# A change to a kernel

A Trainium2 kernel in raw Bass for eight cores. Each change is traced through the code before it is run; then its result is given, and at the end why.

## The inputs

From the reference program:

~~~python
D_MODEL = 1024
BATCH = 8
SEQ = 4096
DEPTH = 1
CONV_CH = D_MODEL // 2
CONV_K = 31
POOL_CH = D_MODEL // 2
POOL_WINDOWS = (2, 4, 8, 16)
N_POOL_GROUPS = len(POOL_WINDOWS)
POOL_GROUP_CH = POOL_CH // N_POOL_GROUPS
POOL_GROUP_OUT = D_MODEL // N_POOL_GROUPS
N_BRANCH = 2
COL_A_VAL = CONV_CH
COL_A_GATE = 2 * CONV_CH
COL_POOL = 2 * CONV_CH + POOL_CH
COL_GATE_A = COL_POOL + D_MODEL
IN_COLS = COL_POOL + N_BRANCH * D_MODEL
D_FF = ((8 * D_MODEL // 3 + 127) // 128) * 128
FFN_K = 3
ALPHA = (2.0 * DEPTH) ** 0.25
BETA = (8.0 * DEPTH) ** -0.25
LN_EPS = 1e-5
N_MOD = 6
def setup_inputs(seed: int = 0) -> dict:
    key = jax.random.key(seed)
    ks = jax.random.split(key, 24)
    f32 = jnp.float32
    L = DEPTH
    def nrm(k, shape, scale):
        return jax.random.normal(k, shape, f32) * scale
    def gain(k, shape):
        return 1.0 + 0.05 * jax.random.normal(k, shape, f32)
    return {
        "x": jax.random.normal(ks[0], (BATCH, SEQ, D_MODEL), f32),
        "c": jax.random.normal(ks[1], (BATCH, D_MODEL), f32),
        "w_ada": nrm(ks[2], (L, D_MODEL, N_MOD * D_MODEL), 0.5 * D_MODEL ** -0.5),
        "b_ada": nrm(ks[3], (L, N_MOD * D_MODEL), 0.02),
        "w_in": nrm(ks[4], (L, D_MODEL, IN_COLS), D_MODEL ** -0.5),
        "w_dw_a": nrm(ks[5], (L, CONV_K, CONV_CH), CONV_K ** -0.5),
        "b_dw_a": nrm(ks[6], (L, CONV_CH), 0.02),
        "ln_a_g": gain(ks[7], (L, CONV_CH)),
        "ln_a_b": nrm(ks[8], (L, CONV_CH), 0.02),
        "w_pw_a": nrm(ks[9], (L, CONV_CH, D_MODEL), BETA * CONV_CH ** -0.5),
        "w_pool": nrm(ks[10], (L, N_POOL_GROUPS, POOL_GROUP_CH, POOL_GROUP_OUT), BETA * POOL_GROUP_CH ** -0.5),
        "pool_scale": gain(ks[11], (L, D_MODEL)),
        "w_out": nrm(ks[12], (L, D_MODEL, D_MODEL), BETA * D_MODEL ** -0.5),
        "ln1_g": gain(ks[13], (L, D_MODEL)),
        "ln1_b": nrm(ks[14], (L, D_MODEL), 0.02),
        "w_up": nrm(ks[15], (L, D_MODEL, 2 * D_FF), BETA * D_MODEL ** -0.5),
        "w_dw_f": nrm(ks[16], (L, FFN_K, 2 * D_FF), FFN_K ** -0.5),
        "b_dw_f": nrm(ks[17], (L, 2 * D_FF), 0.02),
        "w_down": nrm(ks[18], (L, D_FF, D_MODEL), BETA * D_FF ** -0.5),
        "ln2_g": gain(ks[19], (L, D_MODEL)),
        "ln2_b": nrm(ks[20], (L, D_MODEL), 0.02),
    }
~~~

## The kernel

This version passes the check below. Parts that the changes do not touch are left out, as marked.

~~~python
import numpy as np
from contextlib import ExitStack
import concourse.bass as bass
import concourse.mybir as mybir
from concourse.bass_utils import run_bass_kernel_spmd
F32 = mybir.dt.float32
BF16 = mybir.dt.bfloat16
AF = mybir.ActivationFunctionType
ALU = mybir.AluOpType
P = 128
D = 1024
S = 4096
T = 512
NT = S // T
NSUB = T // P
KC = D // P
CONV_K = 31
DFF = 2816
NFF = DFF // P
ALPHA = 2.0 ** 0.25
EPS = 1e-5
NXS = 3
NY = 4
PAD = 31
C_BDWA = 0
C_LNAG = 4
C_LNAB = 8
C_PSC = 12
C_WDWF = 20
C_BDWF = 152
C_C = 196
C_RCNT = 204
C_BADA = 268
C_TAP = 316
NCOLS = 444
NDIR = 8
NCAST = 21
SB_BASE = 16512
SB_END = 229344
PAIRS = ((6, 7), (2, 3), (0, 1), (4, 5))
class Sig:
    def __init__(self, nc, es, name, per):
        self.sem = es.enter_context(nc.semaphore(name))
        self.per = per
    def at(self, it, k):
        return self.sem, it * self.per + k + 1
def build_nc(nt=NT):
    last = nt - 1
    nc = bass.Bass("TRN2", target_bir_lowering=False)
    def din(name, shape, dt=F32):
        return nc.dram_tensor(name, list(shape), dt, kind="ExternalInput").ap()
    def dmid(name, shape, dt):
        return nc.dram_tensor(name, list(shape), dt, kind="Internal").ap()
    x_d = din("x", [S, D])
    cols_d = din("cols", [P, NCOLS])
    ident_d = din("ident", [P, P + 32])
    wada_d = din("wada", [P, 6, KC * D])
    win_d = din("win", [P, 28 * D])
    wout_d = din("wout", [P, KC * D])
    wff_d = din("wff", [66 * P, D])
    wpw_d = din("wpw", [P, 4 * D])
    wpool_d = din("wpool", [P, D])
    lnv_d = din("lnv", [4, D])
    brow_d = din("brow", [1, D])
    out_d = nc.dram_tensor("out", [S, D], F32, kind="ExternalOutput").ap()
    wsc_d = dmid("wsc", [66 * P, D], BF16)
    x1_d = dmid("x1", [S, D], F32)
    h2_d = dmid("h2", [S, D], BF16)
    glu_d = dmid("glu", [4 * P, PAD + S], BF16)
    grow_d = dmid("grow", [1, D], F32)
    es = ExitStack()
    place = [SB_BASE]
    def at(name, off, shape, dt=F32):
        return nc.alloc_sbuf_tensor_at("sb_" + name, list(shape), dt, offset=off)
    def take(nbytes):
        off = place[0]
        place[0] += nbytes
        assert place[0] <= SB_END, place[0]
        return off
    def sb(name, shape, dt=F32):
        n = 4 if dt == F32 else 2
        for d in shape[1:]:
            n *= d
        return at(name, take((n + 31) // 32 * 32), shape, dt)
    cols = sb("cols", [P, NCOLS])
    identb = sb("identb", [P, P], BF16)
    ones_f = sb("ones_f", [P, P])
    modcols = sb("modcols", [P, 6, KC])
    s_bf = sb("s_bf", [P, KC], BF16)
    eps_t, lnt = sb("eps_t", [P, 1]), sb("lnt", [P, 4, NSUB])
    st1, mv1, rs1 = sb("st1", [P, NSUB, 2, 6]), sb("mv1", [P, NSUB, 2]), sb("rs1", [P, NSUB])
    st2, mv2, rs2 = st1, sb("mv2", [P, nt * NSUB, 2]), sb("rs2", [P, nt * NSUB])
    o_st0 = take(192)
    st0, mv0, rs0, nb0 = at("st0", o_st0, [P, NSUB, 2, 6]), sb("mv0", [P, NSUB, 2]), sb("rs0", [P, NSUB]), sb("nb0", [P, NSUB])
    stash = sb("stash", [P, 2 * NFF, 2])
# ... lines 96 to 102 left out
    UP_SLOT = (0, 1, 2, 3, 14, 15, 4, 5) + tuple(range(6, 14)) + (16, 17, 18, 19, 20, 21)
# ... lines 104 to 108 left out
    xr = [at("xr%d" % i, o_xr + 4096 * i, [P, D]) for i in range(NSUB)]
    xb = at("xb", o_xb, [P, NSUB, D], BF16)
    rg = at("rg", o_xb, [P, 4, KC, P], BF16)
    mg = at("mg", o_mg, [P, KC, T], BF16)
    wdn = at("wdn", o_wpool, [P, NFF, D], BF16)
    DN_PARTS = ((0, 1), (1, 5), (5, 13), (13, 14), (14, 17), (17, 22))
    hT = [at("hT0", o_h0, [P, KC, T], BF16), at("hT1", o_h1, [P, KC, T], BF16)]
    o_gs, o_r, o_y = take(4096), take(17280), take(8192)
    glu = at("glu", o_gs, [P, 4, T], BF16)
# ... lines 118 to 137 left out
    identf = at("identf", o_s, [P, P + 32])
    zeros = at("zeros", o_w, [P, 4, PAD], BF16)
    g1b = at("g1b", o_ln1, [P, D])
    s_rep = at("s_rep", o_ln1 + 4096, [P, KC, P], BF16)
    ada_a = at("ada_a", o_wout, [P, KC, KC, P], BF16)
    ada_b = at("ada_b", o_r, [P, KC, KC, P], BF16)
    x2 = [at("x2_%d" % i, o_y + 4096 * i, [P, D]) for i in range(2)]
    ps = es.enter_context(nc.psum_tensor("ps", [P, 8, 512], F32))
    def sig(name, per):
        return Sig(nc, es, name, per)
    q_cols, q_ident, q_ln1, q_ln2 = sig("q_cols", 16), sig("q_ident", 16), sig("q_ln1", 32), sig("q_ln2", 32)
    q_ada = [sig("q_ada%d" % p, 16) for p in range(3)]
    q_rg = sig("q_rg", 16)
    q_win = [sig("q_win%d" % m, 16) for m in range(14)]
    q_wpw, q_wpool = sig("q_wpw", 16), sig("q_wpool", 16)
    q_cast = sig("q_cast", 16)
    q_xr = [sig("q_xr%d" % i, 16) for i in range(NSUB)]
    q_x2 = [sig("q_x2_%d" % i, 16) for i in range(2)]
    q_zero = sig("q_zero", 16)
    q_glu = [sig("q_glu%d" % c, 16) for c in range(4)]
    q_tap = [sig("q_tap%d" % c, 64) for c in range(4)]
    q_x1 = [sig("q_x1_%d" % s, 16) for s in range(NSUB)]
    q_h2 = [sig("q_h2_%d" % i, 16) for i in range(2)]
    q_grow, q_gb, q_brow = sig("q_grow", 16), sig("q_gb", 16), sig("q_brow", 16)
    q_up = [sig("q_up%d" % n, 16) for n in range(NFF)]
    q_dn = [sig("q_dn%d" % i, 16) for i in range(len(DN_PARTS))]
    q_hl = sig("q_hl", 16 * KC)
    q_xs = [sig("q_xs%d" % i, 16) for i in range(NXS)]
    q_out = [sig("q_out%d" % i, 16) for i in range(NXS)]
    t_mod, t_rg = sig("t_mod", 1), sig("t_rg", 1)
    t_tr = sig("t_tr", 4)
    t_a1, t_p, t_conv, t_stat = sig("t_a1", 8), sig("t_p", 4), sig("t_conv", 4), sig("t_stat", 1)
    t_g, t_pw, t_o = sig("t_g", 16), sig("t_pw", 16), sig("t_o", 8)
    t_u, t_d = sig("t_u", 44), sig("t_d", 8)
    a_set = sig("a_set", 2)
    a_sig, a_ub, a_conv, a_ms, a_z = sig("a_sig", 4), sig("a_ub", 4), sig("a_conv", 8), sig("a_ms", 3), sig("a_z", 4)
    a_gate, a_xn, a_xn2 = sig("a_gate", 16), sig("a_xn", 4), sig("a_xn2", 4)
    a_ln1, a_ln2, a_ln0, a_lnf = sig("a_ln1", 2), sig("a_ln2", 2), sig("a_ln0", 4), sig("a_lnf", 8)
    a_ht = sig("a_ht", 8)
    a_mod, a_up, a_stash, a_gelu = sig("a_mod", 8), sig("a_up", 44), sig("a_stash", 44), sig("a_gelu", 22)
    v_wt, v_rep, v_mod, v_row, v_rg, v_fold = sig("v_wt", 4), sig("v_rep", 1), sig("v_mod", 1), sig("v_row", 2), sig("v_rg", 1), sig("v_fold", 8)
    v_glu, v_var, v_z, v_pool, v_gate = sig("v_glu", 4), sig("v_var", 1), sig("v_z", 8), sig("v_pool", 4), sig("v_gate", 16)
    v_sum = sig("v_sum", 6)
    v_res, v_ln1, v_ap, v_ln2, v_ln0 = sig("v_res", 8), sig("v_ln1", 12), sig("v_ap", 8), sig("v_ln2", 12), sig("v_ln0", 12)
    v_nb0, v_nb2 = sig("v_nb0", 2), sig("v_nb2", 1)
    v_u1, v_u2 = sig("v_u1", 44), sig("v_u2", 44)
    v_dm, v_dr, v_lnf, v_apf = sig("v_dm", 8), sig("v_dr", 8), sig("v_lnf", 12), sig("v_apf", 8)
    p_set, p_head, p_win, p_fix = sig("p_set", 3), sig("p_head", 1), sig("p_win", 10), sig("p_fix", 8)
    p_merge, p_carry, p_g, p_next = sig("p_merge", 8), sig("p_carry", 44), sig("p_g", 22), sig("p_next", 4)
    def u_col(base, j, ch):
        return cols[:, base + j * 44 + ch:base + j * 44 + ch + 1]
    def k_front(it):
        return it if it < 2 else 2 * it - 1
    def k_res(it):
        return 2 * it + 4 if it < last else 2 * last + 3
    def slot_here(s, k):
        return q_xr[s].sem, 16 * (k + 1)
    def pair_u(it, n):
        return PAIRS[(26 * it + n) % 4]
    def pair_d(it, s):
        return PAIRS[(26 * it + 22 + s) % 4]
    A, B, C, E = PAIRS
# ... lines 200 to 210 left out
    def pair_o(it, s):
        return (out_pair if it < last else out_pair_last)[s]
    def sync_program(e):
        def load_front(it, s):
            if it == 1:
                e.wait_ge(*a_xn.at(0, s))
            if it >= 3:
                e.wait_ge(*v_ln2.at(it - 3, 3 * s + 2))
                e.wait_ge(q_x1[s].sem, 16 * (it - 2))
            r0 = (it if it < nt else 0) * T + s * P
            e.dma_start(out=xr[s][:, :], in_=(x_d if it < nt else x1_d)[r0:r0 + P, :]).then_inc(q_xr[s].sem, 16)
        def load_third(s):
            if s < 2:
                e.wait_ge(*a_z.at(0, 2 * s + 1))
            else:
                e.wait_ge(*a_xn.at(2, s - 2))
            r0 = 2 * T + s * P
            e.dma_start(out=x2[s % 2][:, :], in_=x_d[r0:r0 + P, :]).then_inc(q_x2[s % 2].sem, 16)
        def load_out_weight(kc):
            s = kc % NSUB
            if kc < NSUB:
                e.wait_ge(*a_xn.at(1, s))
            else:
                e.wait_ge(*v_fold.at(0, s))
            e.dma_start(out=xr[s][:, :], in_=wout_d[:, kc * D:(kc + 1) * D]).then_inc(q_xr[s].sem, 16)
        def load_res(it, s):
            if it == 0:
                e.wait_ge(*v_fold.at(0, 4 + s))
            elif it < last:
                e.wait_ge(*a_xn.at(it + 2, s))
            else:
                e.wait_ge(*v_ln2.at(last - 1, 3 * s + 2))
                e.wait_ge(q_x1[s].sem, 16 * last)
            r0 = it * T + s * P
            e.dma_start(out=xr[s][:, :], in_=x_d[r0:r0 + P, :]).then_inc(q_xr[s].sem, 16)
        def load_taps(it, c):
            if it == 0 and c == 0:
                e.wait_ge(q_zero.sem, 16)
                e.wait_ge(*t_mod.at(1, 0))
            if it > 0:
                e.wait_ge(*t_conv.at(it - 1, c))
            e.wait_ge(q_glu[c].sem, 16 * (it + 1))
            for j in range(4):
                x0 = it * T + PAD - 28 - j
                e.dma_start(out=taps[32 * j:32 * j + 32, 4 * c:4 * c + 4, 0:540],
                            in_=glu_d[c * P:(c + 1) * P, x0:x0 + 540].rearrange("(g p) t -> p g t", g=4)).then_inc(
                    q_tap[c].sem, 16)
        def store_x1(it, s):
            r0 = it * T + s * P
            e.wait_ge(*v_ap.at(it, 2 * s + 1))
            e.dma_start(out=x1_d[r0:r0 + P, :], in_=xr[s][:, :]).then_inc(q_x1[s].sem, 16)
        def load_up(n):
            if n < 16:
                e.wait_ge(*t_g.at(last, 2 * (n - 8) + 1))
            elif n < 18:
                e.wait_ge(*t_pw.at(last, 15))
            else:
                e.wait_ge(*t_o.at(last, 7))
            e.dma_start(out=wup[n][:, :, :, :].rearrange("p w k c -> p w (k c)"),
                        in_=wsc_d[2 * n * P:(2 * n + 2) * P, :].rearrange("(w p) d -> p w d", p=P)).then_inc(
                q_up[n].sem, 16)
        e.dma_start(out=identf[:, :], in_=ident_d).then_inc(q_ident.sem, 16)
        e.dma_start(out=cols[:, :], in_=cols_d).then_inc(q_cols.sem, 16)
        for s in range(NSUB):
            load_front(0, s)
        e.wait_ge(*p_set.at(0, 2))
        e.dma_start(out=glu_d[:, 0:PAD].rearrange("(c p) t -> p c t", p=P), in_=zeros[:, :, :]).then_inc(q_zero.sem, 16)
        for s in range(NSUB):
            load_front(1, s)
        for it in range(nt):
            for c in range(4):
                load_taps(it, c)
            if it == 0:
                e.dma_start(out=g1b[:, :], in_=brow_d.broadcast_to([P, D])).then_inc(q_brow.sem, 16)
                for kc in range(NSUB):
                    load_out_weight(kc)
                for s in range(2):
                    load_third(s)
            if it == 1:
                for s in range(2, 4):
                    load_third(s)
                for kc in range(NSUB, KC):
                    load_out_weight(kc)
            if it > 0:
                for s in range(NSUB):
                    load_res(it - 1, s)
            if it == 1:
                e.wait_ge(*v_fold.at(0, 7))
                for i in range(2):
                    e.dma_start(out=ln1[:, i, :], in_=lnv_d[i:i + 1, :].broadcast_to([P, D])).then_inc(q_ln1.sem, 16)
            if 0 < it < last:
                store_x1(it - 1, 0)
                store_x1(it - 1, 1)
                load_front(it + 2, 0)
                store_x1(it - 1, 2)
                load_front(it + 2, 1)
                store_x1(it - 1, 3)
                load_front(it + 2, 2)
                load_front(it + 2, 3)
        e.wait_ge(q_cast.sem, 16 * NCAST)
        for n in (8, 9, 10, 11):
            load_up(n)
        store_x1(last - 1, 0)
        load_up(12)
        load_up(13)
        store_x1(last - 1, 1)
        load_res(last, 0)
        load_up(14)
        store_x1(last - 1, 2)
        load_res(last, 1)
        load_up(15)
        load_up(16)
        load_up(17)
# ... lines 324 to 326 left out
        def load_norm(it, s):
            if it > 1 and s < 2:
                e.wait_ge(q_out[s].sem, 16 * (2 * (it - 1) if s == 0 else it - 1))
            if s >= 2:
                e.wait_ge(*a_xn2.at(it - 1, s - 2))
            r0 = it * T + s * P
            e.wait_ge(q_x1[s].sem, 16 * (it + 1))
            e.dma_start(out=xs[s % 2][:, :], in_=x1_d[r0:r0 + P, :]).then_inc(q_xs[s % 2].sem, 16)
        def load_xs(it, s):
            if s < 2 and it < last:
                e.wait_ge(*a_xn2.at(it, 2 + s))
            if s < 2 and it == last:
                e.wait_ge(q_out[s].sem, 16 * (2 * it if s == 0 else it))
            if s == 2 and it < last:
                for h in range(2):
# ... lines 342 to 349 left out
        def store_h2(it, s):
            e.wait_ge(*a_xn2.at(it - 1, s))
            r0 = it * T + s * P
            e.dma_start(out=h2_d[r0:r0 + P, :], in_=xn2[:, s % 2, :]).then_inc(q_h2[s % 2].sem, 16)
        def load_h2(it):
            e.wait_ge(*t_u.at(it - 1, 43))
            for h in range(2):
                e.wait_ge(q_h2[h].sem, 32 * it)
            for kc in range(KC):
                e.dma_start(out=hT[0][:, kc, :], in_=h2_d[it * T:(it + 1) * T, kc * P:(kc + 1) * P],
                            transpose=True).then_inc(q_hl.sem, 16)
        def load_down(i):
            a, b = DN_PARTS[i]
            e.dma_start(out=wdn[:, a:b, :], in_=wsc_d[(44 + a) * P:(44 + b) * P, :].rearrange(
                "(c p) d -> p c d", p=P)).then_inc(q_dn[i].sem, 16)
        e.wait_ge(*p_merge.at(last, 7))
        e.dma_start(out=grow_d.rearrange("o (n p) -> p (o n)", p=P), in_=modcols[:, 5, :],
                    allow_slow_non_contiguous=True).then_inc(q_grow.sem, 16)
        load_norm(1, 0)
        load_norm(1, 1)
# ... lines 370 to 384 left out
        for s in range(NSUB):
            e.wait_ge(q_x1[s].sem, 16 * nt)
        e.wait_ge(*v_ln2.at(last, 11))
        load_down(2)
        store_h2(1, 2)
        store_h2(1, 3)
        for it in range(nt):
            if 0 < it < last:
                load_norm(it + 1, 0)
# ... lines 394 to 404 left out
            for s in range(NSUB):
# ... lines 406 to 408 left out
                if s == 0:
                    load_xs(it, 3)
        e.wait_ge(q_out[0].sem, 32 * nt)
        e.wait_ge(q_out[1].sem, 16 * nt)
        e.wait_ge(q_out[2].sem, 16 * nt)
    def tensor_program(e):
        free = {}
        def into(mm, b):
            if b in free:
                mm._wait_ge(*free[b])
        def mod_chunk(stage, b, col):
            for kc in range(KC):
                mm = e.matmul(ps[:, b, col:col + 1], lhsT=stage[:, kc, :], rhs=s_bf[:, kc:kc + 1],
                              start=(kc == 0), stop=(kc == KC - 1))
                if kc == 0:
                    into(mm, b)
            return mm
        def mod_vector(p, stage, b):
            e.wait_ge(q_ada[p].sem, 16)
            for n in range(KC):
                mm = mod_chunk(stage[:, n], b, n)
            mm.then_inc(t_mod.sem, 1)
            free[b] = v_mod.at(p, 0)
        def mod_rows(p, stage, pair):
            e.wait_ge(q_ada[p].sem, 16)
            e.wait_ge(*v_rep.at(0, 0))
            for h in range(2):
                e.wait_ge(*free[pair[h]])
                for kc in range(KC):
                    mm = e.matmul(ps[:, pair[h], :], lhsT=s_rep[:, kc, :], rhs=stage[:, 4 * h:4 * h + 4, kc, :],
                                  start=(kc == 0), stop=(kc == KC - 1))
                free[pair[h]] = v_row.at(0, h)
            mm.then_inc(t_mod.sem, 1)
        def mod_quad(m):
            e.wait_ge(q_rg.sem, 16 * (m + 1))
            for a in range(4):
                mm = mod_chunk(rg[:, a], bank_mod, a)
            mm.then_inc(t_rg.sem, 1)
            free[bank_mod] = v_rg.at(m, 0)
        def transposes(it):
            for q, b in enumerate(banks_tr):
                pb = ps[:, b, :].bitcast(BF16)
                if b in free:
                    e.wait_ge(*free[b])
                for a in range(2):
                    kc = 2 * q + a
                    for s in range(NSUB):
                        mm = e.transpose(pb[:, a * T + s * P:a * T + (s + 1) * P], xb[:, s, kc * P:(kc + 1) * P],
                                         identb[:, :])
                        if kc == 0:
                            mm._wait_ge(*a_xn.at(it, s))
                mm.then_inc(t_tr.sem, 1)
                free[b] = a_ht.at(it, 2 * q + 1)
        def proj(it, k, b, first=False):
            for kc in range(KC):
                if first:
                    e.wait_ge(*a_ht.at(it, kc))
                mm = e.matmul(ps[:, b, :], lhsT=win[:, k, kc, :], rhs=hT[it % 2][:, kc, :], start=(kc == 0),
                              stop=(kc == KC - 1))
                if kc == 0:
                    into(mm, b)
            return mm
        def conv(it, c, b):
            e.wait_ge(*free[b])
            e.wait_ge(q_tap[c].sem, 64 * (it + 1))
            for q in range(8):
                for g in range(4):
                    mm = e.matmul(ps[32 * g:32 * g + 32, b, :], lhsT=wt[:, q * 16 + 4 * c + g, :],
                                  rhs=taps[:, 4 * c + g, 28 - 4 * q:28 - 4 * q + T], start=(q == 0), stop=(q == 7),
                                  tile_position=(0, 32 * g))
            mm.then_inc(t_conv.sem, 1)
            free[b] = a_conv.at(it, 2 * c + 1)
        def stats(it):
            for b in C:
                e.wait_ge(*free[b])
            e.matmul(ps[:, bank_mean, :], lhsT=ones_f[:, :], rhs=nrm[0], start=True, stop=True)._wait_ge(*v_sum.at(it, 4))
            e.matmul(ps[:, bank_sq, :], lhsT=ones_f[:, :], rhs=nrm[2], start=True, stop=True)._wait_ge(
                *v_sum.at(it, 5)).then_inc(t_stat.sem, 1)
            free[bank_mean] = v_z.at(it, 3)
            free[bank_sq] = v_var.at(it, 0)
        def gate(it, j):
            pair = gate_pair[j]
            for w in range(2):
                if it == 0:
                    e.wait_ge(q_win[6 + j].sem, 16)
                proj(it, 12 + 2 * j + w, pair[w]).then_inc(t_g.sem, 1)
                free[pair[w]] = a_gate.at(it, 2 * j + w)
        def branches(it, j):
# ... lines 497 to 509 left out
            e.matmul(ps[:, bd, :], lhsT=wpool[:, g * 256 + (j % 2) * P:g * 256 + (j % 2) * P + P],
                     rhs=pooledT[:, g, :], start=True, stop=True)._wait_ge(
                *v_pool.at(it, g)).then_inc(t_pw.sem, 1)
            free[bd] = v_gate.at(it, 2 * j + 1)
        def mix_out(it, s):
            for h in range(2):
                b = pair_o(it, s)[h]
                for kc in range(KC):
                    if s == 0 and h == 0:
                        e.wait_ge(*p_merge.at(it, kc))
                        if it == 0:
                            e.wait_ge(*v_fold.at(0, kc))
                    mm = e.matmul(ps[:, b, :], lhsT=mg[:, kc, s * P:(s + 1) * P],
                                  rhs=wout[:, kc, h * 512:(h + 1) * 512], start=(kc == 0), stop=(kc == KC - 1))
                    if kc == 0:
                        into(mm, b)
                mm.then_inc(t_o.sem, 1)
                free[b] = v_res.at(it, 2 * s + h)
        e.wait_ge(*a_set.at(0, 1))
        e.wait_ge(*p_set.at(0, 2))
        mod_vector(0, ada_a, A[0])
        mod_vector(1, ada_b, A[1])
        transposes(0)
        for it in range(nt):
            for c in range(4):
                pair = glu_pair[c]
                if it == 0:
                    e.wait_ge(q_win[c].sem, 16)
                proj(it, 2 * c, pair[0], first=(c == 0)).then_inc(t_a1.sem, 1)
                free[pair[0]] = v_glu.at(it, c)
                proj(it, 2 * c + 1, pair[1]).then_inc(t_a1.sem, 1)
                free[pair[1]] = a_sig.at(it, c)
            for g in range(4):
                if it == 0:
                    e.wait_ge(q_win[4 + g // 2].sem, 16)
                proj(it, 8 + g, pool_bank[g]).then_inc(t_p.sem, 1)
                free[pool_bank[g]] = a_ub.at(it, g)
            if it == 1:
                mod_rows(2, ada_a, C)
            gate(it, 0)
            gate(it, 1)
            if it == 0:
                e.wait_ge(*v_wt.at(0, 3))
            for c in range(4):
                conv(it, c, conv_bank[c])
            transposes(it + 1)
            if it > 0:
                mix_out(it - 1, 0)
                mix_out(it - 1, 1)
            stats(it)
            if it > 0:
                mix_out(it - 1, 2)
                mix_out(it - 1, 3)
            gate(it, 2)
            if it == 0:
                e.wait_ge(q_wpw.sem, 16)
                e.wait_ge(q_wpool.sem, 16)
            branches(it, 0)
            branches(it, 1)
            gate(it, 3)
            branches(it, 2)
            gate(it, 4)
            branches(it, 3)
            gate(it, 5)
            branches(it, 4)
            gate(it, 6)
            branches(it, 5)
            gate(it, 7)
            if 1 <= it <= 6:
                mod_quad(it - 1)
            branches(it, 6)
            branches(it, 7)
        for it in range(nt):
            for n in range(NFF):
                if it == 0 and n == 2:
# ... lines 585 to 589 left out
                for w in range(2):
                    b = pair[w]
                    for kc in range(KC):
                        if n == 0 and w == 0:
                            e.wait_ge(*(a_ht.at(nt, kc) if it == 0 else a_mod.at(it - 1, kc)))
                        mm = e.matmul(ps[:, b, :], lhsT=wup[n][:, w, kc, :], rhs=hT[0][:, kc, :],
                                      start=(kc == 0), stop=(kc == KC - 1))
                        if kc == 0:
# ... lines 598 to 620 left out
                for h in range(2):
                    down(s, h, 0, NFF)
    def scalar_program(e):
        def rstd(sg, call, k, lnt, mv, rs, here):
            e.wait_ge(*here)
            e.activation(out=lnt, in_=mv, func=AF.Ln, bias=eps_t[:, 0:1], scale=1.0).then_inc(sg.sem, 1)
            e.activation(out=rs, in_=lnt, func=AF.Exp, scale=-0.5)._wait_ge(*sg.at(call, k)).then_inc(sg.sem, 1)
        def rows_ahead(it, s):
            return x2[s % 2] if it == 2 else xr[s]
        def rstd0(it, h):
            hs = slice(2 * h, 2 * h + 2)
            e.wait_ge(*v_ln0.at(it, 6 * h + 5))
            e.activation(out=lnt[:, 0, hs], in_=mv0[:, hs, 1], func=AF.Ln, bias=eps_t[:, 0:1], scale=1.0).then_inc(
                a_ln0.sem, 1)
            e.activation(out=rs0[:, hs], in_=lnt[:, 0, hs], func=AF.Exp, scale=-0.5)._wait_ge(
                *a_ln0.at(it, 2 * h)).then_inc(a_ln0.sem, 1)
        def rstd2(call, t0, t1):
            ts = slice(t0 * NSUB, t1 * NSUB)
            e.wait_ge(*v_ln2.at(t1 - 1, 11))
            e.activation(out=rs2[:, ts], in_=mv2[:, ts, 1], func=AF.Ln, bias=eps_t[:, 0:1], scale=1.0).then_inc(
                a_ln2.sem, 1)
            e.activation(out=rs2[:, ts], in_=rs2[:, ts], func=AF.Exp, scale=-0.5)._wait_ge(*a_ln2.at(call, 0)).then_inc(
                a_ln2.sem, 1)
        def normalise(it, s):
            if s == 0 and it >= 3:
                e.wait_ge(*t_rg.at(it - 3, 0))
            e.activation(out=xb[:, s, :], in_=rows_ahead(it, s)[:, :], func=AF.Identity, scale=rs0[:, s:s + 1],
                         bias=nb0[:, s:s + 1])._wait_ge(*v_nb0.at(it, s // 2)).then_inc(a_xn.sem, 1)
        def normalise_first(s):
            if s == 0:
                e.wait_ge(*t_rg.at(5, 0))
            e.wait_ge(*slot_here(s, k_front(nt)))
            e.activation(out=xb[:, s, :], in_=xr[s][:, :], func=AF.Identity, scale=rs2[:, s:s + 1],
                         bias=mv2[:, s, 0:1])._wait_ge(*v_nb2.at(0, 0)).then_inc(a_xn.sem, 1)
        def normalise2(it, s):
            r = it * NSUB + s
            k = (4 if s % 2 == 0 else 3) * (it - 1) + s // 2
            e.wait_ge(q_xs[s % 2].sem, 16 * (k + 1))
            if s < 2 and it > 1:
                e.wait_ge(q_out[2].sem, 16 * (it - 1))
            if s >= 2:
                e.wait_ge(q_h2[s % 2].sem, 32 * (it - 1) + 16)
            e.activation(out=xn2[:, s % 2, :], in_=xs[s % 2][:, :], func=AF.Identity, scale=rs2[:, r:r + 1],
                         bias=mv2[:, r, 0:1])._wait_ge(*v_nb2.at(0 if it < last - 1 else 1, 0)).then_inc(a_xn2.sem, 1)
        def modulate(it):
            p = 1 if it < nt else 4
            for kc in range(KC):
                q, a = divmod(kc, 2)
                e.activation(out=hT[it % 2][:, kc, :], in_=ps[:, banks_tr[q], :].bitcast(BF16)[:, a * T:(a + 1) * T],
                             func=AF.Identity, scale=modcols[:, p, kc:kc + 1], bias=modcols[:, p - 1, kc:kc + 1])._wait_ge(
                    *t_tr.at(it, q)).then_inc(a_ht.sem, 1)
        def conv_out(it, c):
            b = conv_bank[c]
            if it == 1 and c == 0:
                e.wait_ge(*a_xn.at(2, 3))
            bias = cols[:, C_BDWA + c:C_BDWA + c + 1]
            e.activation(out=yb[:, c, :], in_=ps[:, b, :], func=AF.Identity, bias=bias, scale=1.0)._wait_ge(
                *t_conv.at(it, c)).then_inc(a_conv.sem, 1)
            if c == 0:
                e.wait_ge(q_glu[0].sem, 16 * (it + 1))
                e.wait_ge(q_glu[1].sem, 16 * (it + 1))
            elif c == 1:
                e.wait_ge(q_glu[2].sem, 16 * (it + 1))
                e.wait_ge(q_glu[3].sem, 16 * (it + 1))
            else:
                e.wait_ge(*v_sum.at(it, 2 * c - 3))
            e.activation(out=nrm[2 if c == 0 else 3], in_=ps[:, b, :], func=AF.Square, bias=bias, scale=1.0).then_inc(
                a_conv.sem, 1)
        def store_glu(it, c):
            e.wait_ge(*v_glu.at(it, c))
            e.dma_start(out=glu_d[c * P:(c + 1) * P, PAD + it * T:PAD + (it + 1) * T], in_=glu[:, c, :]).then_inc(
                q_glu[c].sem, 16)
        def pool_in(it, g):
            if g == 0:
                e.wait_ge(*p_head.at(it, 0))
            e.activation(out=ub[:, g, 15:15 + T], in_=ps[:, pool_bank[g], :], func=AF.Copy)._wait_ge(
                *t_p.at(it, g)).then_inc(a_ub.sem, 1)
        def gates(it, j):
            pair = gate_pair[j]
            if j == 1 and it > 0:
                e.wait_ge(*p_merge.at(it - 1, 7))
            if j == 2:
                e.wait_ge(*v_z.at(it, 7))
            if j >= 3:
                e.wait_ge(*p_merge.at(it, j - 3))
            for w in range(2):
                e.activation(out=sc[:, 2 * (j % 3) + w, :], in_=ps[:, pair[w], :], func=AF.Sigmoid)._wait_ge(
                    *t_g.at(it, 2 * j + w)).then_inc(a_gate.sem, 1)
        e.wait_ge(q_ident.sem, 16)
        e.activation(out=identb[:, :], in_=identf[:, 0:P], func=AF.Copy).then_inc(a_set.sem, 1)
        e.wait_ge(q_cols.sem, 16)
        e.activation(out=s_bf[:, :], in_=cols[:, C_C:C_C + KC], func=AF.Silu).then_inc(a_set.sem, 1)
        e.wait_ge(*p_set.at(0, 2))
        for h in range(2):
# ... lines 715 to 717 left out
        e.wait_ge(*v_mod.at(1, 0))
        modulate(0)
        e.wait_ge(*v_wt.at(0, 3))
        for it in range(nt):
            for c in range(4):
                if it > 0 and c in (0, 2):
                    e.wait_ge(*p_merge.at(it - 1, 5 if c == 0 else 6))
                e.activation(out=sc[:, sig_slot[c], :], in_=ps[:, glu_pair[c][1], :], func=AF.Sigmoid)._wait_ge(
                    *t_a1.at(it, 2 * c + 1)).then_inc(a_sig.sem, 1)
                if c > 0:
                    store_glu(it, c - 1)
            pool_in(it, 0)
            store_glu(it, 3)
            for g in range(1, 4):
                pool_in(it, g)
            if it < last:
                for h in range(2):
                    if it != 1 or h == 1:
                        rstd0(it + 1, h)
            else:
                rstd2(0, 0, last - 1)
            for h in range(2):
                for s in (2 * h, 2 * h + 1):
                    if it == last:
                        normalise_first(s)
                    elif it != 1 or h == 1:
                        normalise(it + 1, s)
                gates(it, h)
            for c in range(4):
                conv_out(it, c)
            modulate(it + 1)
            e.activation(out=nrm[0], in_=ps[:, bank_mean, :], func=AF.Square)._wait_ge(
                *t_stat.at(it, 0)).then_inc(a_ms.sem, 1)
            e.activation(out=nrm[0], in_=nrm[0], func=AF.Ln, bias=eps_t[:, 0:1], scale=1.0)._wait_ge(
                *v_var.at(it, 0)).then_inc(a_ms.sem, 1)
            e.activation(out=nrm[1], in_=nrm[0], func=AF.Exp, scale=-0.5)._wait_ge(
                *a_ms.at(it, 1)).then_inc(a_ms.sem, 1)
            for c in range(4):
                e.activation(out=zT[:, c, :], in_=yb[:, c, :], func=AF.Silu,
                             scale=cols[:, C_LNAG + c:C_LNAG + c + 1], bias=cols[:, C_LNAB + c:C_LNAB + c + 1])._wait_ge(
                    *v_z.at(it, 4 + c)).then_inc(a_z.sem, 1)
            gates(it, 2)
            if it > 0:
                rstd(a_ln1, it - 1, 0, lnt[:, 1, :], mv1[:, :, 1], rs1[:, :], v_ln1.at(it - 1, 11))
            for j in range(3, KC):
                gates(it, j)
                if it == 0 and j == 5:
                    rstd0(2, 0)
                    for s in range(2):
                        normalise(2, s)
        norm_after = ((8, 10, 17, 19), (8, 10, 12, 14))
        def modulate2(it):
            for kc in range(KC):
                i = e.activation(out=hT[0][:, kc, :], in_=hT[0][:, kc, :], func=AF.Identity, scale=modcols[:, 4, kc:kc + 1],
                                 bias=modcols[:, 3, kc:kc + 1])
                if kc == 0:
                    i._wait_ge(q_hl.sem, 16 * KC * it)
                i.then_inc(a_mod.sem, 1)
        def gelu(it, n):
            e.wait_ge(*v_u2.at(it, 2 * n + 1))
            if it > 0:
                e.wait_ge(*p_carry.at(it - 1, 2 * n + 1))
            e.activation(out=yg[n % NY], in_=yg[n % NY],
                         func=AF.Gelu_apprx_tanh).then_inc(a_gelu.sem, 1)
        for it in range(nt):
            for n in range(NFF):
                for w in range(2):
                    ch = w * NFF + n
                    b = pair_u(it, n)[w]
                    if w == 0 and n >= NY:
                        e.wait_ge(*p_g.at(it, n - NY))
                    if w == 0 and n == 0 and 0 < it:
                        e.wait_ge(*p_next.at(it - 1, 3))
                    if it == 0 and w == 0 and n < 2:
                        e.wait_ge(*p_merge.at(last, 7))
                    e.activation(out=(yv, yg)[w][n % NY], in_=ps[:, b, :], func=AF.Identity,
                                 scale=u_col(C_WDWF, 2, ch), bias=cols[:, C_BDWF + ch:C_BDWF + ch + 1])._wait_ge(
                        *t_u.at(it, 2 * n + w)).then_inc(a_up.sem, 1)
                    e.activation(out=stash[:, ch, :], in_=ps[:, b, T - 2:T], func=AF.Copy).then_inc(a_stash.sem, 1)
                if n > 0:
                    gelu(it, n - 1)
                if it == 0 and n == 3:
                    rstd(a_ln1, last, 0, lnt[:, 1, :], mv1[:, :, 1], rs1[:, :], v_ln1.at(last, 11))
                if it == 0 and n == 16:
                    rstd2(1, last - 1, nt)
                if it < last and n in norm_after[it > 0]:
                    normalise2(it + 1, norm_after[it > 0].index(n))
# ... lines 805 to 809 left out
    def vector_program(e):
        def row_stats(sg, call, s, rows, st, mv):
            for a in range(2):
                e.bn_stats(out=st[:, s, a, :], in_=rows[:, a * 512:(a + 1) * 512]).then_inc(sg.sem, 1)
            e.bn_aggr(out=mv, in_=st[:, s, :, :].rearrange("p a b -> p (a b)"))._wait_ge(
                *sg.at(call, 3 * s + 1)).then_inc(sg.sem, 1)
        def front_stats(it, s):
            if it == 2:
                e.wait_ge(q_x2[s % 2].sem, 16 * (s // 2 + 1))
            else:
                e.wait_ge(*slot_here(s, k_front(it)))
            row_stats(v_ln0, it, s, x2[s % 2] if it == 2 else xr[s], st0, mv0[:, s, :])
        def shift0(it, h):
            hs = slice(2 * h, 2 * h + 2)
            e.scalar_tensor_tensor(out=nb0[:, hs], in0=mv0[:, hs, 0], scalar=-1.0, in1=rs0[:, hs], op0=ALU.mult,
                                   op1=ALU.mult)._wait_ge(*a_ln0.at(it, 2 * h + 1)).then_inc(v_nb0.sem, 1)
        def shift2(call, t0, t1):
            ts = slice(t0 * NSUB, t1 * NSUB)
            e.scalar_tensor_tensor(out=mv2[:, ts, 0], in0=mv2[:, ts, 0], scalar=-1.0, in1=rs2[:, ts], op0=ALU.mult,
                                   op1=ALU.mult)._wait_ge(*a_ln2.at(call, 1)).then_inc(v_nb2.sem, 1)
        def apply_rows(sg, call, s, rows, mv, rs, gain, bias):
            e.scalar_tensor_tensor(out=rows[:, :], in0=rows[:, :], scalar=mv[:, s, 0:1], in1=gain,
                                   op0=ALU.subtract, op1=ALU.mult).then_inc(sg.sem, 1)
            e.scalar_tensor_tensor(out=rows[:, :], in0=rows[:, :], scalar=rs[:, s:s + 1], in1=bias,
                                   op0=ALU.mult, op1=ALU.add)._wait_ge(*sg.at(call, 2 * s)).then_inc(sg.sem, 1)
            e.wait_ge(*sg.at(call, 2 * s + 1))
        def mix_res(it, s):
            rows = xr[s]
            e.wait_ge(*slot_here(s, k_res(it)))
            for h in range(2):
                hs = slice(h * 512, (h + 1) * 512)
                e.scalar_tensor_tensor(out=rows[:, hs], in0=rows[:, hs], scalar=ALPHA, in1=ps[:, pair_o(it, s)[h], :],
                                       op0=ALU.mult, op1=ALU.add)._wait_ge(*t_o.at(it, 2 * s + h)).then_inc(v_res.sem, 1)
        def mix_norm(it, s):
            e.wait_ge(*v_res.at(it, 2 * s + 1))
            row_stats(v_ln1, it, s, xr[s], st1, mv1[:, s, :])
        def mix_apply(it, s):
            if s == 0:
                e.wait_ge(*a_ln1.at(it, 1))
                if it == 0:
                    e.wait_ge(q_ln1.sem, 32)
            apply_rows(v_ap, it, s, xr[s], mv1, rs1, ln1[:, 0, :], ln1[:, 1, :])
        def mix_stats(it, s):
            row_stats(v_ln2, it, s, xr[s], st2, mv2[:, it * NSUB + s, :])
        def mod_out(p, b):
            i = e.scalar_tensor_tensor(out=modcols[:, p, :], in0=ps[:, b, 0:KC], scalar=1.0 if p == 1 else 0.0,
                                       in1=cols[:, C_BADA + 8 * p:C_BADA + 8 * p + 8], op0=ALU.add, op1=ALU.add)
            i._wait_ge(*t_mod.at(p, 0)).then_inc(v_mod.sem, 1)
        def mod_quad_out(m):
            p, n = 3 + m // 2, 4 * (m % 2)
            e.scalar_tensor_tensor(out=modcols[:, p, n:n + 4], in0=ps[:, bank_mod, 0:4], scalar=1.0 if p == 4 else 0.0,
                                   in1=cols[:, C_BADA + 8 * p + n:C_BADA + 8 * p + n + 4], op0=ALU.add,
                                   op1=ALU.add)._wait_ge(*t_rg.at(m, 0)).then_inc(v_rg.sem, 1)
        def gate_glu(it, c):
            b = glu_pair[c][0]
            e.wait_ge(*a_sig.at(it, c))
            e.tensor_tensor(out=glu[:, c, :], in0=ps[:, b, :], in1=sc[:, sig_slot[c], :], op=ALU.mult)._wait_ge(
                *t_a1.at(it, 2 * c)).then_inc(v_glu.sem, 1)
        def gate_products(it, j):
            bc, bd = branch_pair[j]
            q = 2 * (j % 3)
            e.wait_ge(*a_gate.at(it, 2 * j + 1))
            e.tensor_tensor(out=sc[:, q, :], in0=ps[:, bc, :], in1=sc[:, q, :], op=ALU.mult)._wait_ge(
                *t_pw.at(it, 2 * j)).then_inc(v_gate.sem, 1)
            e.scalar_tensor_tensor(out=sc[:, q + 1, :], in0=ps[:, bd, :], scalar=cols[:, C_PSC + j:C_PSC + j + 1],
                                   in1=sc[:, q + 1, :], op0=ALU.mult, op1=ALU.mult)._wait_ge(
                *t_pw.at(it, 2 * j + 1)).then_inc(v_gate.sem, 1)
        def fold(kc):
            e.wait_ge(*slot_here(kc % NSUB, 2 + kc // NSUB))
            e.tensor_tensor(out=wout[:, kc, :], in0=xr[kc % NSUB][:, :], in1=g1b[:, :], op=ALU.mult).then_inc(
                v_fold.sem, 1)
        def presum(it, c):
            e.wait_ge(*a_conv.at(it, 2 * c + 1))
            if c == 1:
                e.tensor_tensor(out=nrm[0], in0=yb[:, 0, :], in1=yb[:, 1, :], op=ALU.add).then_inc(v_sum.sem, 1)
                e.tensor_tensor(out=nrm[2], in0=nrm[2], in1=nrm[3], op=ALU.add).then_inc(v_sum.sem, 1)
            else:
                e.tensor_tensor(out=nrm[0], in0=nrm[0], in1=yb[:, c, :], op=ALU.add)._wait_ge(
                    *v_sum.at(it, 2 * c - 4)).then_inc(v_sum.sem, 1)
                e.tensor_tensor(out=nrm[2], in0=nrm[2], in1=nrm[3], op=ALU.add)._wait_ge(
                    *v_sum.at(it, 2 * c - 3)).then_inc(v_sum.sem, 1)
        def pool_out(it, g):
            src = win2[g % 2]
            e.wait_ge(*p_win.at(it, (g + 1) * (g + 2) // 2 - 1))
            e.scalar_tensor_tensor(out=pooledT[:, g, :], in0=src[:, 15:15 + T], scalar=1.0 / (2 << g),
                                   in1=ub[:, g, 15:15 + T], op0=ALU.mult, op1=ALU.subtract).then_inc(v_pool.sem, 1)
# ... lines 896 to 909 left out
        mod_out(1, A[1])
        for it in range(nt):
            ahead = it + 1
            gate_glu(it, 0)
# ... lines 914 to 936 left out
            if it < last:
                for h in range(2):
                    if it != 1 or h == 1:
                        shift0(ahead, h)
            else:
                shift2(0, 0, last - 1)
            pool_out(it, 2)
# ... lines 944 to 960 left out
            for c in range(4):
                e.tensor_tensor(out=yb[:, c, :], in0=yb[:, c, :], in1=ps[:, bank_mean, :], op=ALU.subtract).then_inc(
                    v_z.sem, 1)
            e.wait_ge(*a_ms.at(it, 2))
            for c in range(4):
                e.tensor_tensor(out=yb[:, c, :], in0=yb[:, c, :], in1=nrm[1], op=ALU.mult)._wait_ge(
                    *v_z.at(it, c)).then_inc(v_z.sem, 1)
            if it > 0:
                mix_res(it - 1, 2)
# ... lines 970 to 972 left out
            for j in range(KC):
# ... lines 974 to 982 left out
                if 1 <= it <= 6 and j == 6:
                    mod_quad_out(it - 1)
        for it in range(nt):
            for n in range(NFF):
                for w in range(2):
# ... lines 988 to 1005 left out
                if it == 0 and n == 17:
                    shift2(1, last - 1, nt)
            if it == 0:
                e.wait_ge(q_ln2.sem, 32)
                e.wait_ge(q_gb.sem, 16)
            for s in range(NSUB):
                pair = pair_d(it, s)
                i = s % NXS
                rows = xs[i]
                here = (4 * it + (2 if it < last else 0), 3 * it + (2 if it < last else 0), it, 4 * it + (3 if it < last else 1))[s]
                for h in range(2):
                    b = pair[h]
# ... lines 1018 to 1028 left out
    def gpsimd_program(e):
        cast = [0]
        def cast_ffn(count):
            for k in range(cast[0], min(cast[0] + count, NCAST)):
                i = k + NDIR
                e.dma_start(out=wsc_d[2 * i * P:(2 * i + 2) * P, :], in_=wff_d[2 * i * P:(2 * i + 2) * P, :]).then_inc(
                    q_cast.sem, 16)
            cast[0] += count
        def load_ada(p, stage):
            e.dma_start(out=stage[:, :, :, :].rearrange("p n k c -> p (n k c)"), in_=wada_d[:, p, :]).then_inc(
                q_ada[p].sem, 16)
        def load_quad(m):
            p, n = 3 + m // 2, 4 * (m % 2)
            e.dma_start(out=rg[:, :, :, :].rearrange("p n k c -> p (n k c)"),
                        in_=wada_d[:, p, n * D:(n + 4) * D]).then_inc(q_rg.sem, 16)
        def load_up(n):
            e.dma_start(out=wup[n][:, :, :, :].rearrange("p w k c -> p w (k c)"),
                        in_=wff_d[2 * n * P:(2 * n + 2) * P, :].rearrange("(w p) d -> p w d", p=P)).then_inc(
                q_up[n].sem, 16)
        def load_down(i):
            a, b = DN_PARTS[i]
            e.dma_start(out=wdn[:, a:b, :], in_=wff_d[(44 + a) * P:(44 + b) * P, :].rearrange(
                "(c p) d -> p c d", p=P)).then_inc(q_dn[i].sem, 16)
        def load_in(m):
            e.dma_start(out=win[:, 2 * m:2 * m + 2, :, :].rearrange("p n k c -> p (n k c)"),
                        in_=win_d[:, 2 * m * D:(2 * m + 2) * D]).then_inc(q_win[m].sem, 16)
# ... lines 1055 to 1072 left out
        for it in range(nt):
            k0 = 0
            for g in range(4):
                e.wait_ge(*a_ub.at(it, g))
                for k in range(g + 1):
                    sh, lo = 1 << k, (2 << k) - 1
                    dst = win2[k % 2]
                    a = ub[:, g, :] if k == 0 else win2[(k - 1) % 2]
                    if k > 0:
                        e.wait_ge(*p_win.at(it, k0 - 1))
# ... lines 1083 to 1087 left out
                                    op=ALU.add).then_inc(p_win.sem, 1)
                    k0 += 1
                if it == 0:
                    n = (2 << g) - 1
                    src = win2[g % 2]
                    e.wait_ge(*p_win.at(0, k0 - 1))
                    e.tensor_tensor(out=src[:, 15:15 + n], in0=src[:, 15:15 + n],
                                    in1=cols[:, C_RCNT + g * 16:C_RCNT + g * 16 + n], op=ALU.mult)._wait_ge(
                        *v_pool.at(0, g)).then_inc(p_fix.sem, 1)
                    e.tensor_tensor(out=pooledT[:, g, 0:n], in0=src[:, 15:15 + n], in1=ub[:, g, 15:15 + n],
                                    op=ALU.subtract)._wait_ge(*p_fix.at(0, 2 * g)).then_inc(p_fix.sem, 1)
            if it < last:
                e.wait_ge(*v_pool.at(it, 3))
                if it == 0:
                    e.wait_ge(*p_fix.at(0, 7))
                e.tensor_copy(out=ub[:, :, 0:15], in_=ub[:, :, T:T + 15]).then_inc(p_head.sem, 1)
            if it == last:
                e.wait_ge(*t_a1.at(last, 7))
                for n in range(4):
                    load_up(n)
                e.wait_ge(*t_p.at(last, 3))
                for n in (6, 7):
                    load_up(n)
                e.wait_ge(*t_conv.at(last, 3))
                for n in (4, 5):
                    load_up(n)
                e.wait_ge(*t_tr.at(nt, 3))
                load_down(4)
            if 1 <= it <= 6:
                e.wait_ge(*v_z.at(it, 7))
                load_quad(it - 1)
            for j in range(KC):
                q = 2 * (j % 3)
                if 0 < it < last and j in (1, 3, 5, 7) and (it > 1 or j > 3):
                    cast_ffn(1)
                if it > 0 and j == 0:
                    e.wait_ge(*t_o.at(it - 1, 7))
                e.tensor_tensor(out=mg[:, j, :], in0=sc[:, q, :], in1=sc[:, q + 1, :], op=ALU.add)._wait_ge(
                    *v_gate.at(it, 2 * j + 1)).then_inc(p_merge.sem, 1)
        for it in range(nt):
            def product(n):
                e.wait_ge(*v_u2.at(it, 2 * n))
                if it > 0:
                    e.wait_ge(*p_carry.at(it - 1, 2 * n))
                    if n == 0:
                        e.wait_ge(*t_d.at(it - 1, 7))
                e.tensor_tensor(out=gT[:, n, :], in0=yg[n % NY], in1=yv[n % NY], op=ALU.mult)._wait_ge(
                    *a_gelu.at(it, n)).then_inc(p_g.sem, 1)
            if it > 0:
                e.wait_ge(*p_next.at(it - 1, 3))
            for n in range(NFF):
                if it > 0:
                    for w in range(2):
                        y = (yv, yg)[w][n % NY][:, 0:2]
                        e.tensor_tensor(out=y, in0=y, in1=carry[:, w * NFF + n, :], op=ALU.add)._wait_ge(
                            *v_u2.at(it, 2 * n + w)).then_inc(p_carry.sem, 1)
# ... lines 1144 to 1168 left out
def _colmajor(v, nchunk):
    return np.ascontiguousarray(v.reshape(nchunk, P).T)
def _prep_shared(w_ada, b_ada, w_in, w_dw_a, b_dw_a, ln_a_g, ln_a_b, w_pw_a, w_pool, pool_scale, w_out,
# ... lines 1172 to 1190 left out
    def chunk_cols(wm, n):
        return wm[:, n * P:(n + 1) * P].reshape(KC, P, P).transpose(1, 0, 2).reshape(P, KC * P)
# ... lines 1193 to 1212 left out
    ident = np.concatenate([np.eye(P, dtype=f), np.tile(np.eye(32, dtype=f), (4, 1))], axis=1)
# ... lines 1214 to 1237 left out
~~~

## The check

Each version is built for the chip and then run in the instruction-level simulator with its race detector on. The run must end, and the outputs must be finite and agree with the reference within bounds. A version can fail by a data race, a semaphore race, a deadlock, NaN or inf, wrong values, a read of memory that it has not written, or a refusal by the build. The simulator fills memory that was never written with NaN and refuses most reads of bytes that still belong to an earlier tile.

## Change 1, to the kernel above

~~~diff
--- before.py
+++ after.py
@@ -66,6 +66,7 @@
     wsc_d = dmid("wsc", [66 * P, D], BF16)
     x1_d = dmid("x1", [S, D], F32)
     h2_d = dmid("h2", [S, D], BF16)
+    xn_d = dmid("xn", [T, D], BF16)
     glu_d = dmid("glu", [4 * P, PAD + S], BF16)
     grow_d = dmid("grow", [1, D], F32)
     es = ExitStack()
@@ -161,6 +162,7 @@
     q_grow, q_gb, q_brow = sig("q_grow", 16), sig("q_gb", 16), sig("q_brow", 16)
     q_up = [sig("q_up%d" % n, 16) for n in range(NFF)]
     q_dn = [sig("q_dn%d" % i, 16) for i in range(len(DN_PARTS))]
+    q_xn, q_ht = sig("q_xn", 16), sig("q_ht", 16 * KC)
     q_hl = sig("q_hl", 16 * KC)
     q_xs = [sig("q_xs%d" % i, 16) for i in range(NXS)]
     q_out = [sig("q_out%d" % i, 16) for i in range(NXS)]
@@ -278,8 +280,15 @@
         for s in range(NSUB):
             load_front(1, s)
         for it in range(nt):
+            if it == 1:
+                for s in range(2, 4):
+                    load_third(s)
             for c in range(4):
                 load_taps(it, c)
+            e.wait_ge(*a_xn.at(it + 1, 3))
+            if it > 0:
+                e.wait_ge(q_ht.sem, 16 * KC * it)
+            e.dma_start(out=xn_d.rearrange("(s p) d -> p s d", p=P), in_=xb[:, :, :]).then_inc(q_xn.sem, 16)
             if it == 0:
                 e.dma_start(out=g1b[:, :], in_=brow_d.broadcast_to([P, D])).then_inc(q_brow.sem, 16)
                 for kc in range(NSUB):
@@ -287,13 +296,15 @@
                 for s in range(2):
                     load_third(s)
             if it == 1:
-                for s in range(2, 4):
-                    load_third(s)
                 for kc in range(NSUB, KC):
                     load_out_weight(kc)
             if it > 0:
                 for s in range(NSUB):
                     load_res(it - 1, s)
+            e.wait_ge(q_xn.sem, 16 * (it + 1))
+            for kc in range(KC):
+                e.dma_start(out=hT[(it + 1) % 2][:, kc, :], in_=xn_d[:, kc * P:(kc + 1) * P], transpose=True).then_inc(
+                    q_ht.sem, 16)
             if it == 1:
                 e.wait_ge(*v_fold.at(0, 7))
                 for i in range(2):
@@ -552,7 +563,6 @@
                 e.wait_ge(*v_wt.at(0, 3))
             for c in range(4):
                 conv(it, c, conv_bank[c])
-            transposes(it + 1)
             if it > 0:
                 mix_out(it - 1, 0)
                 mix_out(it - 1, 1)
@@ -644,6 +654,8 @@
         def normalise(it, s):
             if s == 0 and it >= 3:
                 e.wait_ge(*t_rg.at(it - 3, 0))
+            if it == 2 and s == 0:
+                e.wait_ge(q_xn.sem, 16)
             e.activation(out=xb[:, s, :], in_=rows_ahead(it, s)[:, :], func=AF.Identity, scale=rs0[:, s:s + 1],
                          bias=nb0[:, s:s + 1])._wait_ge(*v_nb0.at(it, s // 2)).then_inc(a_xn.sem, 1)
         def normalise_first(s):
@@ -662,12 +674,19 @@
                 e.wait_ge(q_h2[s % 2].sem, 32 * (it - 1) + 16)
             e.activation(out=xn2[:, s % 2, :], in_=xs[s % 2][:, :], func=AF.Identity, scale=rs2[:, r:r + 1],
                          bias=mv2[:, r, 0:1])._wait_ge(*v_nb2.at(0 if it < last - 1 else 1, 0)).then_inc(a_xn2.sem, 1)
+        def modulate_rows(it):
+            p = 1 if it < nt else 4
+            for kc in range(KC):
+                i = e.activation(out=hT[it % 2][:, kc, :], in_=hT[it % 2][:, kc, :], func=AF.Identity,
+                                 scale=modcols[:, p, kc:kc + 1], bias=modcols[:, p - 1, kc:kc + 1])
+                if kc == 0:
+                    i._wait_ge(q_ht.sem, 16 * KC * it)
+                i.then_inc(a_ht.sem, 1)
         def modulate(it):
-            p = 1 if it < nt else 4
             for kc in range(KC):
                 q, a = divmod(kc, 2)
                 e.activation(out=hT[it % 2][:, kc, :], in_=ps[:, banks_tr[q], :].bitcast(BF16)[:, a * T:(a + 1) * T],
-                             func=AF.Identity, scale=modcols[:, p, kc:kc + 1], bias=modcols[:, p - 1, kc:kc + 1])._wait_ge(
+                             func=AF.Identity, scale=modcols[:, 1, kc:kc + 1], bias=modcols[:, 0, kc:kc + 1])._wait_ge(
                     *t_tr.at(it, q)).then_inc(a_ht.sem, 1)
         def conv_out(it, c):
             b = conv_bank[c]
@@ -745,7 +764,6 @@
                 gates(it, h)
             for c in range(4):
                 conv_out(it, c)
-            modulate(it + 1)
             e.activation(out=nrm[0], in_=ps[:, bank_mean, :], func=AF.Square)._wait_ge(
                 *t_stat.at(it, 0)).then_inc(a_ms.sem, 1)
             e.activation(out=nrm[0], in_=nrm[0], func=AF.Ln, bias=eps_t[:, 0:1], scale=1.0)._wait_ge(
@@ -761,6 +779,8 @@
                 rstd(a_ln1, it - 1, 0, lnt[:, 1, :], mv1[:, :, 1], rs1[:, :], v_ln1.at(it - 1, 11))
             for j in range(3, KC):
                 gates(it, j)
+                if j == 4:
+                    modulate_rows(it + 1)
                 if it == 0 and j == 5:
                     rstd0(2, 0)
                     for s in range(2):
@@ -1111,10 +1131,10 @@
                 e.wait_ge(*t_conv.at(last, 3))
                 for n in (4, 5):
                     load_up(n)
-                e.wait_ge(*t_tr.at(nt, 3))
+                e.wait_ge(q_xn.sem, 16 * nt)
                 load_down(4)
             if 1 <= it <= 6:
-                e.wait_ge(*v_z.at(it, 7))
+                e.wait_ge(q_xn.sem, 16 * (it + 1))
                 load_quad(it - 1)
             for j in range(KC):
                 q = 2 * (j % 3)
~~~

### Trace

1. Hunks in order.
 - `xn_d`: new Internal DRAM tensor [512, 1024] BF16.
 - `q_xn` (16 per trip) and `q_ht` (128 per trip): two semaphores.
 - `sync_program`: `load_third(2..3)` moves ahead of `load_taps` at it = 1; xb is stored to `xn_d`; eight transposing DMAs write `hT[(it + 1) % 2]`.
 - `tensor_program`: `transposes(it + 1)` goes, so of the PE's transposes only `transposes(0)` is left.
 - `normalise`: wait on `q_xn` at it == 2.
 - `modulate_rows`: in-place on hT, after `gates(it, 4)`; `modulate(it + 1)` goes from its old place.
 - `gpsimd_program`: `load_down(4)` and `load_quad` wait on `q_xn`.

2. Operand rules. The store maps row s*128+p of `xn_d` to `xb[p, s, :]`. The load takes `xn_d[:, kc*P:(kc+1)*P]`, [512,128], into `hT[..][:, kc, :]`, [128,512], so column t = s*128+p, the same layout the PE path gave. The Trainium skill's DMA page asks for HWDGE, a 2-byte dtype, an SBUF destination and a partition count that is a multiple of 16. BF16 from the sync queue with 128 partitions meets these, and `load_h2` has the identical shape. Adding up the semaphores gives about 150 of the 256 on the core, of which some are reserved. ScalarE in place from SBUF to SBUF is legal.

3. Who writes `xn_d` before its first read? The sync queue issues the store, then `e.wait_ge(q_xn.sem, 16 * (it + 1))`, then the transposes. At it=0 that is 16, at it=3 64, at it=7 128. Only one store is in flight at a time, so the full count means landed data. Reuse: at it=1 the store waits `q_ht` >= 128, all eight transposes of it=0 being complete; at it=7 it waits 896. Both directions close.

4. Does the store read a complete xb? It waits `a_xn.at(it + 1, 3)`: 8 at it=0, 12 at it=1, 36 at it=7. ScalarE raises `a_xn` in order, four per call, and `normalise(2, 0..1)` at the end of trip 0 takes 9 and 10. Count 12 is therefore `normalise(2, 3)`. Correct.

5. Can xb be overwritten during the store?
 - `normalise(1, *)` follows `modulate(0)`, which waited on `t_tr.at(0, 3)`, so the PE is done with it.
 - `normalise(2, 0)` has the new `q_xn` wait of 16.
 - `normalise(3, 0)` waits `t_rg.at(0, 0)`, from `mod_quad(0)`, which needs `q_rg`, from `load_quad(0)`, which waits `q_xn` 32.
 - `normalise_first(0)` waits `t_rg.at(5, 0)`, behind `load_quad(5)` and `q_xn` 112.
 The aliasing `rg` is written only after the store of the same trip has finished. Ordered throughout.

6. Does a transpose write hT while the PE still reads it? At trip it the destination is the buffer of trip it-1, last read by `gate(it - 1, 7)`. That raises `t_g.at(it - 1, 15)`, which ScalarE's `gates(it - 1, 7)` awaits; `normalise(it + 1, 3)` comes later on the same engine, and the sync queue waits for it. For it=1 this is `normalise(2, 3)`, in trip 1, after `gates(0, 7)`. For it=7, hT[0] was read by gate(6, 7), before `normalise_first(3)`. At it=0, hT[1] has no earlier reader in the printed code. The dropped PE order is replaced by this chain.

7. `modulate_rows` waits `q_ht` at 128*(it+1): 128 in trip 0, 1024 in trip 7. The eight DMAs share one semaphore; the skill warns against inferring one of several DMAs from a partial count, but this is the sum of all eight, and the next eight are issued behind `a_xn.at(it + 2, 3)`. `a_ht` still gets 8 per call, so `proj(..., first=True)` reads modulated data. In trip 7 the scale is `modcols[:, 4]`: `t_g.at(7, 9)` follows `mod_quad(5)` on the PE, whose `into` waits `v_gate.at(6, 10)`, which VectorE raises after `mod_quad_out(4)`, so rows 3 and 4 are written.

8. PSUM after the removal. Each bank's `free[b]` now holds its preceding user's release instead of an `a_ht` value. `mix_out`, `stats` and `proj` wait on it. The `proj` calls earlier in the trip set these keys, so `free[b]` in `conv` and `stats` finds an entry as it did. After a conv the entry is `a_conv.at(it, 2 * c + 1)`, the second of the two reads. No bank is left unguarded in printed lines.

9. `load_quad` loses `v_z.at(it, 7)`. It protected xb by way of stats following the transposes; `q_xn` protects the new reader directly. `load_down(4)` keeps `t_conv.at(last, 3)` just above it and exchanges the PE reader of xb for the DMA reader. `rg` is covered, since a_xn of call 8 follows `t_rg.at(5, 0)`.

10. Deadlock, trip 0. Sync waits a_xn 8, then `a_z.at(0, 1)` and `a_z.at(0, 3)`, then the store. ScalarE reaches `modulate_rows(1)` after `gates(0, 4)`, needing `p_merge.at(0, 1)`, which depends on PE work only from trip 0. `load_out_weight(0)` now sits behind a_xn 8 rather than 5. `fold(0)` always needed `shift0(1, 0)`, and both `shift0` calls are adjacent, so no fold can precede the second. No cycle.

11. Deadlock, trip 1. Sync waits a_xn 9 and 10, from ScalarE's trip 0 after `modulate_rows(1)`, whose transposes are already issued. Moving `load_third(2..3)` ahead of `load_taps(1, c)` supplies the rows for a_xn 12, without which the new wait could not be met unless they had been loaded earlier; they are. `normalise(2, 2)` needs `shift0(2, 1)` on VectorE. `load_out_weight(4..7)` now comes after that. If `fold(4)` stood ahead of `shift0(2, 1)` in VectorE's trip 1, this would close a cycle; the calls of `fold` are left out, so this is not decided. The printed bound is that folds finish before `mix_out(0, 0)`, after `conv(1, 3)`, so a place after `shift0` is open.

12. Deadlock, middle and last trips. At it=4 the transposes follow `load_res(3, s)`, which waits a_xn of call 5, already met. `store_x1` and `load_front` come after them, and need `rstd(a_ln1, ...)`, ahead of the j loop and of `modulate_rows`. GpSimd waits `q_xn` before `p_merge.at(it, 0)`; the chain behind the store uses `p_merge` of trip it-1 only (`gates(it, 1)`, sigmoids). At it=7 `q_xn` 128 hangs on `normalise_first`, which precedes `gates(7, 1)`. No cycle.

13. Transposing streams: only the sync queue transposes, in FFN too, so the skill's corruption of two streams does not arise.

14. Weighing. No certain fault was found. The riskiest new access is the transposing write into hT against the PE's reads, closed by `e.wait_ge(*a_xn.at(it + 1, 3))` behind `gates(it - 1, 7)`. The remaining doubt is a hang at trip 1 from the unprinted place of `fold(4..7)`. The forecast is that the version passes.

Verdict before the run: it passes the check (chance of passing: 77 in 100).

### Result

The version passed the check. It also gave the right result on a Trainium2 chip.

## Why change 1 passed

A near version deadlocked:

~~~text
DeadlockException: Deadlock detected!
simulate(): machine quiescent with 40 timeline(s) still parked — deadlock:
  core 0 I-11481: parked on SemWait { wait: SyncWait { sync_type: semaphore, id: 129, ant_name: Some("q_x2_0"), wait_mode: sem_ge_imm, wait_value: Some(32), wait_reg: None }, receive_overhead_ns: 11 }
  core 0 I-13651: parked on SemWait { wait: SyncWait { sync_type: semaphore, id: 225, ant_name: Some("v_pool"), wait_mode: sem_ge_imm, wait_value: Some(5), wait_reg: None }, receive_overhead_ns: 8 }
[cut]
~~~

From that version to this one:

~~~diff
--- before.py
+++ after.py
@@ -281,4 +281,7 @@
             load_front(1, s)
         for it in range(nt):
+            if it == 1:
+                for s in range(2, 4):
+                    load_third(s)
             for c in range(4):
                 load_taps(it, c)
@@ -294,6 +297,4 @@
                     load_third(s)
             if it == 1:
-                for s in range(2, 4):
-                    load_third(s)
                 for kc in range(NSUB, KC):
                     load_out_weight(kc)
~~~

The new store adds `e.wait_ge(*a_xn.at(it + 1, 3))` to the in-order sync program. At it = 1 that is count 12, raised only by `normalise(2, 3)`, which reads rows loaded into `x2[1]` by `load_third(3)`. Those loads are issued by the same sync program, so they must precede the wait. The moved `for s in range(2, 4): load_third(s)` puts them first. Their own waits, `a_xn.at(2, 0)` and `a_xn.at(2, 1)` (9 and 10), are met by `normalise(2, s)` for s = 0 and 1 at the end of ScalarE's trip 0, after `modulate_rows(1)`, so nothing circles back.

The near version left the loads behind the wait. Its message shows the missing load: `q_x2_0` parked at 32 is `front_stats(2, 2)`, which waits `16 * (s // 2 + 1)`, the second load into `x2[0]`. Sync's own line is not among those shown, but the old kernel passed with these loads behind `load_taps(1, c)`, and `a_xn` 12 cannot be met without them, so sync was held at that wait with the load behind it. The `v_pool` wait of 5 is `v_pool.at(1, 0)`, likely another engine waiting on the stalled VectorE. In the old kernel no `a_xn.at(2, 3)` wait stood ahead of these loads. The deciding rule, a queue's own wait must not precede the load that satisfies it, comes from the code and the message.

The trace in hindsight. The forecast was right. Step 11 decided it: the moved `load_third(2..3)` supplies the rows for `a_xn` 12. Step 10 is false in "then `a_z.at(0, 1)` and `a_z.at(0, 3)`, then the store": the store is issued directly after the `a_xn` 8 wait, and the two `a_z` waits come later, before the `q_xn` wait and the transposes. Its finding of no cycle survives the correction. Step 12 wrongly lists `gates(it, 1)` in the chain behind the store: on ScalarE `normalise(it + 1, 3)` comes before it, so of the two only the sigmoid waits stand in that chain, and its finding of no cycle also holds. Step 11's doubt about where `fold(4..7)` stands rested on left-out lines; the run shows no hang there. The chip run also gave the right result.

To carry over. When a wait is inserted into an in-order issuing program, check whether the count it needs depends on loads which that same program issues later, tracing the special trips (here it = 1) by number.
